# A change to a kernel

A Trainium2 kernel in Tile. Each change is traced through the code before it is run; then its result is given, and at the end why.

## The inputs

From the reference program:

~~~python
D_MODEL = 2048
BATCH = 1
SEQ = 256
DEPTH = 1
HEAD_DIM = 128
ROPE_THETA = 10000.0
Q_BLOCK = 128
NEG_INF = -1e30
FOX_HEADS = 6
NSA_HEADS = 4
CMP_LEN = 32
CMP_STRIDE = 16
CMP_HIDDEN = 256
SLC_LEN = 64
SLC_TOPN = 16
WIN = 512
SLC_FORCE = 1e4
DSA_HEADS = 6
DSA_KV_RANK = 256
IDX_HEADS = 16
IDX_DIM = 64
IDX_TOPK_MAX = 256
D_FF = ((8 * D_MODEL + 3 * 256 - 1) // (3 * 256)) * 256
PLE_DIM = 256
ALPHA = (2 * DEPTH) ** 0.25
BETA = (8 * DEPTH) ** -0.25
IN_COLS = sum(w for _, w in SPLITS)
kernel_name = 'hybrid_fox_nsa_dsa_deepnorm'
_drawn_inputs = setup_inputs
def setup_inputs(seed: int = 0) -> dict:
    key = jax.random.key(seed)
    ks = jax.random.split(key, 24)
    L, D = DEPTH, D_MODEL
    cw = CMP_LEN * HEAD_DIM
    def nrm(k, shape, s):
        return jax.random.normal(k, shape, jnp.float32) * s
    return {
        'x': nrm(ks[0], (BATCH, SEQ, D), 1.0),
        'p': nrm(ks[1], (DEPTH, BATCH, SEQ, PLE_DIM), 1.0),
        'w_in': nrm(ks[2], (L, D, IN_COLS), D ** -0.5),
        'fox_f_bias': 3.0 + nrm(ks[3], (L, FOX_HEADS), 0.5),
        'nsa_pe_k': nrm(ks[4], (L, CMP_LEN, HEAD_DIM), 0.1),
        'nsa_pe_v': nrm(ks[5], (L, CMP_LEN, HEAD_DIM), 0.1),
        'nsa_cmp_k1': nrm(ks[6], (L, cw, CMP_HIDDEN), cw ** -0.5),
        'nsa_cmp_k2': nrm(ks[7], (L, CMP_HIDDEN, HEAD_DIM), CMP_HIDDEN ** -0.5),
        'nsa_cmp_v1': nrm(ks[8], (L, cw, CMP_HIDDEN), cw ** -0.5),
        'nsa_cmp_v2': nrm(ks[9], (L, CMP_HIDDEN, HEAD_DIM), CMP_HIDDEN ** -0.5),
        'dsa_kv_norm': 1.0 + nrm(ks[10], (L, DSA_KV_RANK), 0.02),
        'dsa_kv_up': nrm(ks[11], (L, DSA_KV_RANK, 2 * HEAD_DIM), DSA_KV_RANK ** -0.5),
        'w_br_fox': nrm(ks[12], (L, FOX_HEADS * HEAD_DIM, D), (FOX_HEADS * HEAD_DIM) ** -0.5),
        'w_br_nsa': nrm(ks[13], (L, NSA_HEADS * HEAD_DIM, D), (NSA_HEADS * HEAD_DIM) ** -0.5),
        'w_br_dsa': nrm(ks[14], (L, DSA_HEADS * HEAD_DIM, D), (DSA_HEADS * HEAD_DIM) ** -0.5),
        'w_out': nrm(ks[15], (L, D, D), BETA * D ** -0.5),
        'ln1_g': 1.0 + nrm(ks[16], (L, D), 0.02),
        'ln1_b': nrm(ks[17], (L, D), 0.02),
        'w_ffn_in': nrm(ks[18], (L, D, 2 * D_FF), BETA * D ** -0.5),
        'w_ffn_out': nrm(ks[19], (L, D_FF, D), BETA * D_FF ** -0.5),
        'ln2_g': 1.0 + nrm(ks[20], (L, D), 0.02),
        'ln2_b': nrm(ks[21], (L, D), 0.02),
        'w_ple_in': nrm(ks[22], (L, PLE_DIM, D), BETA * PLE_DIM ** -0.5),
        'w_ple_gate': nrm(ks[23], (L, D, D), D ** -0.5),
    }
def setup_inputs(seed=0):
    import zlib
    import numpy as np
    out = dict(_drawn_inputs(seed))
    spreads = {}
    factors = {'nsa_pe_k': 8.0,
     'nsa_pe_v': 7.818,
     'nsa_cmp_k1': 3.347,
     'nsa_cmp_k2': 3.238,
     'dsa_kv_norm': 8.0,
     'ln1_g': 8.341,
     'ln1_b': 8.123,
     'ln2_g': 8.657,
     'ln2_b': 8.327,
     'fox_f_bias': 3.867}
    for name, (base, spread) in spreads.items():
        noise = np.random.default_rng([zlib.crc32(name.encode()), seed]).standard_normal(out[name].shape)
        drawn = base * np.exp(spread * noise) if base else spread * noise
        out[name] = jnp.asarray(drawn.astype(out[name].dtype))
    for name, factor in factors.items():
        out[name] = (out[name] * factor).astype(out[name].dtype)
    return out
~~~

## The kernel

This version passes the check below. Parts that the changes do not touch are left out, as marked.

~~~python
import math
from contextlib import ExitStack
import numpy as np
import concourse.bass as bass
import concourse.tile as tile
from concourse import mybir
from concourse._compat import with_exitstack
F32 = mybir.dt.float32
F32R = mybir.dt.float32r
AF = mybir.ActivationFunctionType
ALU = mybir.AluOpType
P = 128
S = 256
DM = 2048
KT = DM // P
DFF = 5632
HD = 128
SCALE = HD ** -0.5
ALPHA = 2.0 ** 0.25
NEG = -1e30
BIG = 3e38
NCMP = 15
PSUM = bass.MemoryType.PSUM
# ... lines 24 to 50 left out
def _const_array():
    parts, at = [], 0
    def add(name, a):
        nonlocal at
        full = np.zeros((P, a.shape[1]), np.float32)
        full[: a.shape[0]] = a
        CONST[name] = (at, a.shape[1])
        at += a.shape[1]
        parts.append(full)
    i = np.arange(P)
    causal = np.where(i[None, :] <= i[:, None], 0.0, NEG).astype(np.float32)
    add("ident", np.eye(P, dtype=np.float32))
    add("mask", np.concatenate([causal, np.zeros((P, P), np.float32), causal], 1))
    add("tri", (i[:, None] <= i[None, :]).astype(np.float32))
    def tables(dim):
        inv = np.float32(1.0) / (np.float32(10000.0) ** (np.arange(0, dim, 2, dtype=np.float32) / np.float32(dim)))
        ang = np.arange(S, dtype=np.float32)[:, None] * inv[None, :].astype(np.float32)
        return np.cos(ang).astype(np.float32), np.sin(ang).astype(np.float32)
    c, s = tables(HD)
    for h in range(2):
        add(f"cos{h}", np.concatenate([c[h * P:(h + 1) * P]] * 2, 1))
        add(f"sin{h}", s[h * P:(h + 1) * P])
    ends = np.arange(NCMP) * 16 + 31
    add("cosc", np.concatenate([c[ends]] * 2, 1))
    add("sinc", s[ends])
    c, s = tables(64)
    for h in range(2):
        add(f"icos{h}", np.concatenate([c[h * P:(h + 1) * P]] * 2, 1))
        add(f"isin{h}", s[h * P:(h + 1) * P])
    ok = (ends[None, :] <= np.arange(S)[:, None]).astype(np.float32)
    for h in range(2):
        add(f"cmask{h}", np.where(ok[h * P:(h + 1) * P] > 0, 0.0, NEG).astype(np.float32))
    for h in range(2):
        add(f"cok{h}", ok[h * P:(h + 1) * P])
    add("two", np.concatenate([np.eye(NCMP, dtype=np.float32)] * 2, 0))
    return np.concatenate(parts, 1)
_CONSTS = _const_array()
@with_exitstack
def build(ctx: ExitStack, tc: tile.TileContext, A: dict):
    nc = tc.nc
    PE, DVE, ACT, POOL = nc.tensor, nc.vector, nc.scalar, nc.gpsimd
# ... lines 92 to 106 stand in the diff
        ACT.activation(hi, src, AF.Copy)
        DVE.tensor_sub(lo, src, hi.bitcast(F32))
    def weight_group(src, nk, w):
        raw = wp.tile([P, 1024], F32, name="raw", bufs=3)
        hi = wp.tile([P, 1024], F32R, name="whi")
        lo = wp.tile([P, 1024], F32R, name="wlo")
        n = nk * w
        nc.sync.dma_start(raw[:, :n].rearrange("p (k w) -> p k w", k=nk), src)
# ... lines 115 to 143 stand in the diff
            self.t = []
            for pool in pools:
                self.add(pool)
        def add(self, pool):
            self.t.append(tuple(pool.tile([P, 4, S], F32R, name=f"k4{x}", tag="k4") for x in "hl"))
        def __call__(self, k):
            h, l = self.t[k // 4]
            return h[:, k % 4, :], l[:, k % 4, :]
        def put(self, k, n, half, src, hi_from=None):
            h, l = self.t[k // 4]
# ... lines 154 to 199 stand in the diff
            DVE.tensor_tensor(o3, s3, bc_heads(cos, nh), op=ALU.mult)
            DVE.tensor_tensor(b3[:, :, :h], s3[:, :, h:], bc_heads(sin, nh), op=ALU.mult)
            DVE.tensor_tensor(b3[:, :, h:], s3[:, :, :h], bc_heads(sin, nh), op=ALU.mult)
            DVE.tensor_sub(o3[:, :, :h], o3[:, :, :h], b3[:, :, :h])
# ... lines 204 to 222 stand in the diff
            rr = sm.tile([P, 2], F32, name="rr")
            DVE.reciprocal(rr, rs)
            if gate is not None:
# ... lines 226 to 375 stand in the diff
                    b = blk[j][:, g * 4 + l, :]
# ... lines 377 to 387 stand in the diff
            DVE.tensor_copy(x, pg[:, :32].rearrange("p (n c) -> p n c", n=2)[:, :, :NCMP])
            DVE.tensor_mul(u, x, x)
            DVE.tensor_mul(u, u, x)
            DVE.scalar_tensor_tensor(u, u, 0.044715, x, op0=ALU.mult, op1=ALU.add)
# ... lines 392 to 489 stand in the diff
                if mix is not None:
                    DVE.tensor_add(g[:, h, :], g[:, h, :], mix[:, h, :])
            mix = g
        mixT.add(k4b)
        for h in range(2):
            to_dmajor(mixT, 4 * n, mix[:, h, :], h)
    Y = [[yp.tile([P, 512], F32, name="y") for _ in range(4)] for _ in range(2)]
    mhalf = keep.tile([P, 1], F32, name="mhalf")
    POOL.memset(mhalf, -0.5)
    def residual(n, ps, old, stats):
        for h in range(2):
            DVE.scalar_tensor_tensor(Y[h][n], old(h), ALPHA, ps[h], op0=ALU.mult, op1=ALU.add)
# ... lines 502 to 504 left out
    def params(g, b):
        out = []
        for n in range(4):
            t = g_tile()
            for i, a in enumerate((g, b)):
                nc.gpsimd.dma_start(t[:, i, :], A[a][n * 512:(n + 1) * 512].partition_broadcast(P))
            out.append(t)
        return out
    def layer_norm(stats, gb, T, pool):
        for _ in range(4):
            T.add(pool)
        for h in range(2):
            mv = st.tile([P, 2], F32, name="mv")
            rstd = st.tile([P, 1], F32, name="rstd")
            DVE.bn_aggr(mv, stats[h])
            DVE.tensor_scalar(rstd, mv[:, 1:2], 1e-5, None, op0=ALU.add)
# ... lines 521 to 536 stand in the diff
    hT = Halves()
# ... lines 538 to 544 stand in the diff
        ps = gemm(A["ffn_in"][11 + c], hT, KT, 512)
        actT.add(k4 if 3 <= c < 7 else k4b)
        for h in range(2):
            DVE.tensor_mul(a[:, h, :], a[:, h, :], ps[h])
# ... lines 549 to 555 stand in the diff
    pT = tuple(k4.tile([P, 2, S], F32R, name=f"pT{x}", tag="k4") for x in "hl")
    pr = g_tile()
    nc.sync.dma_start(pr[:, 0, :], A["pT"].rearrange("p k t -> p (k t)"))
# ... lines 559 to 565 stand in the diff
        E.append(e)
# ... lines 567 to 573 stand in the diff
            DVE.tensor_mul(s[:, h, :], s[:, h, :], E[n][:, h, :])
            DVE.tensor_add(s[:, h, :], s[:, h, :], Y[h][n])
            nc.sync.dma_start(A["out"][h, :, n * 512:(n + 1) * 512], s[:, h, :])
def _tiles(w, width):
    k, n = w.shape
    return np.ascontiguousarray(w.reshape(k // P, P, n // width, width).transpose(2, 1, 0, 3))
def _pack(i):
    i = {n: np.asarray(a) for n, a in i.items()}
    w_in = i["w_in"][0]
    d = {}
    for name, cols in CHUNKS.items():
        w = np.concatenate([w_in[:, a:b] for a, b in cols], 1)
        d["att_" + name] = _tiles(w, w.shape[1])[0]
    a, b = _cols("gate")
    d["gate"] = _tiles(w_in[:, a:b], 512)
    for n in ("fox", "nsa", "dsa"):
        d["br_" + n] = _tiles(i["w_br_" + n][0], 512)
    for n in ("out", "ffn_in", "ffn_out", "ple_in", "ple_gate"):
        d["w_out" if n == "out" else n] = _tiles(i["w_" + n][0], 512)
    x = i["x"][0]
    d["x"] = x.reshape(2, P, DM)
    d["xT"] = _tiles(np.ascontiguousarray(x.T), S)[0]
    d["pT"] = _tiles(np.ascontiguousarray(i["p"][0, 0].T), S)[0]
    d["peT"] = np.stack([i["nsa_pe_k"][0].T, i["nsa_pe_v"][0].T], 1)
    d["cmp1"] = np.stack([i[f"nsa_cmp_{n}1"][0].reshape(32, P, 256).transpose(1, 0, 2) for n in "kv"], 0)
    d["cmp2"] = np.stack([i[f"nsa_cmp_{n}2"][0].reshape(2, P, P).transpose(1, 0, 2) for n in "kv"], 1)
    d["kvup"] = i["dsa_kv_up"][0].reshape(2, P, 256).transpose(1, 0, 2)
    for n in ("dsa_kv_norm", "fox_f_bias", "ln1_g", "ln1_b", "ln2_g", "ln2_b"):
        d[n] = i[n][0]
    d["consts"] = _CONSTS
    return {n: np.ascontiguousarray(a) for n, a in d.items()}
def kernel(**inputs):
    import concourse.bacc as bacc
    from concourse.bass_utils import run_bass_kernel_spmd
    nc = bacc.Bacc("TRN2", target_bir_lowering=False, num_devices=1)
    arrays = _pack(inputs)
    A = {n: nc.dram_tensor(n, a.shape, mybir.dt.from_np(a.dtype), kind="ExternalInput").ap() for n, a in arrays.items()}
    A["out"] = nc.dram_tensor("out", (2, P, DM), F32, kind="ExternalOutput").ap()
# ... lines 612 to 615 left out
~~~

## The check

Each version is built for the chip and then run in the instruction-level simulator with its race detector on. The run must end, and the outputs must be finite and agree with the reference within bounds. A version can fail by a data race, a semaphore race, a deadlock, NaN or inf, wrong values, a read of memory that it has not written, or a refusal by the build. The simulator fills memory that was never written with NaN and refuses most reads of bytes that still belong to an earlier tile. Tile gives a tile its slot at its first write; tiles of one tag take their slots in the order in which the code first writes them, while other ready work may be reordered; a deadlock over slots is found when the kernel is built.

## Change 1, to the kernel above

~~~diff
--- before.py
+++ after.py
@@ -92,15 +92,12 @@
     keep = ctx.enter_context(tc.tile_pool(name="keep", bufs=1))
     wp = ctx.enter_context(tc.tile_pool(name="wp", bufs=4))
     k4 = ctx.enter_context(tc.tile_pool(name="k4", bufs=16))
-    gp = ctx.enter_context(tc.tile_pool(name="gp", bufs=5))
+    gp = ctx.enter_context(tc.tile_pool(name="gp", bufs=4))
     acc = ctx.enter_context(tc.tile_pool(name="acc", bufs=4, space=PSUM))
-    tpp = ctx.enter_context(tc.tile_pool(name="tpp", bufs=2, space=PSUM))
-    scp = ctx.enter_context(tc.tile_pool(name="scp", bufs=2, space=PSUM))
+    scp = ctx.enter_context(tc.tile_pool(name="scp", bufs=4, space=PSUM))
     ident = keep.tile([P, P], F32, name="ident")
     def acc_tile():
         return acc.tile([P, 512], F32, name="acc")
-    def tp_tile():
-        return tpp.tile([P, 512], F32, name="tp")
     def sc_tile():
         return scp.tile([P, 512], F32, name="sc")
     def halves(src, hi, lo):
@@ -115,29 +112,46 @@
         halves(raw[:, :n], hi[:, :n], lo[:, :n])
         v = lambda t: t[:, :n].rearrange("p (k w) -> p k w", k=nk)
         return v(hi), v(lo)
-    def gemm(src, X, kt, w, first=1, last=1):
+    side = []
+    def add(gen, *after):
+        task = {"gen": gen, "after": after, "done": False}
+        side.append(task)
+        return task
+    def tick(n=1, width=2):
+        for _ in range(n):
+            ready = [t for t in side if all(u["done"] for u in t["after"])][:width]
+            if not ready:
+                return False
+            t = ready[0]
+            side.remove(t)
+            try:
+                next(t["gen"])
+                side.insert(min(width - 1, len(side)), t)
+            except StopIteration:
+                t["done"] = True
+        return True
+    def gemm(src, X, kt, w, sizes=(), ticks=1):
         ps = [acc_tile() for _ in range(2)]
         nk = 1
         while nk * 2 * w <= 1024 and nk < 8:
             nk *= 2
-        groups = [(k, min(nk, kt - k)) for k in range(0, kt, nk)]
-        ng = len(groups)
-        sizes = [first] + [1] * (ng - first - last) + [last]
-        at = 0
-        for n in sizes:
+        rest, at = list(sizes), 0
+        while at < kt:
             W = []
-            for k0, nk in groups[at:at + n]:
-                W.append((k0, nk) + weight_group(src[:, k0:k0 + nk, :], nk, w))
-            at += n
+            for n in rest.pop(0) if rest else [nk]:
+                n = min(n, kt - at)
+                W.append((at, n) + weight_group(src[:, at:at + n, :], n, w))
+                at += n
             for half in range(2):
                 o = ps[half][:, :w]
                 c = slice(half * P, (half + 1) * P)
-                for k0, nk, hi, lo in W:
-                    for k in range(k0, k0 + nk):
+                for k0, n, hi, lo in W:
+                    for k in range(k0, k0 + n):
                         xh, xl = X(k)
                         PE.matmul(o, xh[:, c], hi[:, k - k0, :], start=(k == 0), stop=False)
                         PE.matmul(o, xl[:, c], hi[:, k - k0, :], start=False, stop=False)
                         PE.matmul(o, xh[:, c], lo[:, k - k0, :], start=False, stop=(k == kt - 1))
+            tick(ticks)
         return ps
     class Halves:
         def __init__(self, *pools):
@@ -154,46 +168,69 @@
             c = slice(half * P, (half + 1) * P)
             halves(src, h[:, k % 4:k % 4 + n, c], l[:, k % 4:k % 4 + n, c])
     def to_dmajor(X, k0, src, half):
-        tp = tp_tile()
+        tp = sc_tile()
         for i in range(4):
             PE.transpose(tp[:, i * P:(i + 1) * P], src[:, i * P:(i + 1) * P], ident)
         X.put(k0, 4, half, tp.rearrange("p (n t) -> p n t", n=4))
+    def g_tile():
+        return gp.tile([P, 2, 512], F32, name="g", tag="g")
+    def gates(n):
+        G = {}
+        for b, name in enumerate(("fox", "nsa", "dsa")):
+            ps = gemm(A["gate"][b * 4 + n], X, KT, 512)
+            G[name] = g_tile()
+            for h in range(2):
+                ACT.activation(G[name][:, h, :], ps[h], AF.Sigmoid)
+        return G
     with ExitStack() as at:
-        ka = at.enter_context(tc.tile_pool(name="ka", bufs=8))
+        ka = at.enter_context(tc.tile_pool(name="ka", bufs=7))
         cp = at.enter_context(tc.tile_pool(name="cp", bufs=1))
         tm = at.enter_context(tc.tile_pool(name="tm", bufs=2))
         sm = at.enter_context(tc.tile_pool(name="sm", bufs=4))
         X = Halves(*[k4] * 4)
-        for g in range(4):
-            raw = wp.tile([P, 1024], F32, name="raw", bufs=3)
-            nc.sync.dma_start(raw, A["xT"][:, g * 4:(g + 1) * 4, :].rearrange("p k t -> p (k t)"))
-            h, l = X.t[g]
-            halves(raw, h.rearrange("p k t -> p (k t)"), l.rearrange("p k t -> p (k t)"))
-        nconst = _CONSTS.shape[1]
-        cst = cp.tile([P, nconst], F32, name="cst")
-        nc.gpsimd.dma_start(cst, A["consts"])
+        x_at = [0]
+        def load_x(k):
+            while x_at[0] <= k:
+                k0 = x_at[0]
+                n = 2 if k0 < 4 else 4
+                raw = wp.tile([P, 4, S], F32, name="raw", bufs=3)
+                nc.sync.dma_start(raw[:, :n, :], A["xT"][:, k0:k0 + n, :])
+                h, l = X.t[k0 // 4]
+                b = slice(k0 % 4, k0 % 4 + n)
+                halves(raw[:, :n, :], h[:, b, :], l[:, b, :])
+                x_at[0] = k0 + n
+        def X_first(k):
+            load_x(k)
+            return X(k)
+        cst = cp.tile([P, _CONSTS.shape[1]], F32, name="cst")
         C = {n: cst[:, a:a + w] for n, (a, w) in CONST.items()}
-        POOL.tensor_copy(ident, C["ident"])
         gkv = cp.tile([P, 256], F32, name="gkv")
-        nc.gpsimd.dma_start(gkv, A["dsa_kv_norm"].partition_broadcast(P))
         fbias = cp.tile([P, 6], F32, name="fbias")
-        nc.gpsimd.dma_start(fbias, A["fox_f_bias"].partition_broadcast(P))
         peT = cp.tile([P, 2, 32], F32, name="peT")
-        nc.gpsimd.dma_start(peT, A["peT"])
         kvup = cp.tile([P, 2, 256], F32, name="kvup")
-        nc.gpsimd.dma_start(kvup, A["kvup"])
         cmp2 = cp.tile([P, 2, 2, P], F32, name="cmp2")
-        nc.gpsimd.dma_start(cmp2, A["cmp2"])
         half_c = cp.tile([P, 2], F32, name="half_c")
-        POOL.memset(half_c, -0.5)
         ones = cp.tile([P, P], F32, name="ones")
-        POOL.memset(ones, 1.0)
+        def load_constants():
+            yield
+            yield
+            yield
+            nc.sync.dma_start(cst, A["consts"])
+            POOL.tensor_copy(ident, C["ident"])
+            POOL.memset(half_c, -0.5)
+            POOL.memset(ones, 1.0)
+            yield
+            nc.sync.dma_start(gkv, A["dsa_kv_norm"].partition_broadcast(P))
+            nc.sync.dma_start(fbias, A["fox_f_bias"].partition_broadcast(P))
+            nc.sync.dma_start(peT, A["peT"])
+            nc.sync.dma_start(kvup, A["kvup"])
+            nc.sync.dma_start(cmp2, A["cmp2"])
         def bc_heads(t, nh):
             return t.unsqueeze(1).broadcast_to([t.shape[0], nh, t.shape[1]])
         def rope(src, nh, d, cos, sin, out):
             n = src.shape[0]
             h = d // 2
-            tb = tm.tile([P, 512], F32, name="rb")
+            tb = tm.tile([P, 512], F32, name="rb", bufs=1)
             s3 = src.rearrange("p (n d) -> p n d", n=nh)
             o3 = out.rearrange("p (n d) -> p n d", n=nh)
             b3 = tb[:n, :nh * d].rearrange("p (n d) -> p n d", n=nh)
@@ -204,19 +241,19 @@
             DVE.tensor_add(o3[:, :, h:], o3[:, :, h:], b3[:, :, h:])
         def transposed(src, dst, copy=None):
             n = src.shape[1] // P
-            tp = tp_tile()
+            tp = sc_tile()
             for i in range(n):
                 PE.transpose(tp[:, i * P:(i + 1) * P], src[:, i * P:(i + 1) * P], ident)
             (copy or ACT.copy)(dst, tp[:, :n * P].rearrange("p (n t) -> p n t", n=n))
-        def softmax(qT, kT, mask, neg_scale, gate=None):
+        def softmax(qT, kT, mask, gate, out):
             ps = sc_tile()
             PE.matmul(ps[:, 0:P], qT[:, 0:P], kT[:, 0:P], start=True, stop=True)
             PE.matmul(ps[:, P:384], qT[:, P:S], kT, start=True, stop=True)
-            p = tm.tile([P, 384], F32, name="p", bufs=3)
+            p = tm.tile([P, 384], F32, name="p")
             nm = sm.tile([P, 2], F32, name="nm")
             rs = sm.tile([P, 2], F32, name="rs")
             for h, c in enumerate((slice(0, P), slice(P, 384))):
-                DVE.tensor_tensor_reduce(p[:, c], ps[:, c], mask[:, c], scale=neg_scale, scalar=BIG,
+                DVE.tensor_tensor_reduce(p[:, c], ps[:, c], mask[:, c], scale=-SCALE, scalar=BIG,
                                          op0=ALU.add, op1=ALU.min, accum_out=nm[:, h:h + 1])
                 ACT.activation(p[:, c], p[:, c], AF.Exp, bias=nm[:, h:h + 1], scale=-1.0,
                                accum_out=rs[:, h:h + 1])
@@ -226,150 +263,171 @@
                 DVE.tensor_mul(rr, rr, gate)
             for h, c in enumerate((slice(0, P), slice(P, 384))):
                 DVE.tensor_scalar(p[:, c], p[:, c], rr[:, h:h + 1], None, op0=ALU.mult)
-            tp = tp_tile()
+            yield
+            tp = sc_tile()
             for i in range(3):
                 PE.transpose(tp[:, i * P:(i + 1) * P], p[:, i * P:(i + 1) * P], ident)
-            pT = tm.tile([P, 384], F32, name="pT")
-            ACT.copy(pT, tp[:, :384])
-            return pT
+            ACT.copy(out, tp[:, :384])
+        def probs():
+            return tm.tile([P, 384], F32, name="pT")
         def values(po, v, pT, start, stop):
             PE.matmul(po[:, 0:S], v(0), pT[:, 0:S], start=start, stop=False)
             PE.matmul(po[:, P:S], v(1), pT[:, S:384], start=False, stop=stop)
         def put_o(hl, po):
             halves(po[:, :S], *hl)
-        def chunk(name):
+        def chunk(name, **kw):
             w = sum(b - a for a, b in CHUNKS[name])
-            return gemm(A["att_" + name], X, KT, w)
-        ps = chunk("c1")
+            return gemm(A["att_" + name], kw.pop("x", X), KT, w, **kw)
+        hs = [slice(0, P), slice(P, S)]
         nsT = ka.tile([P, 4, S], F32, name="nsT", tag="ka")
         dkT = ka.tile([P, 4, S], F32, name="dkT", tag="ka")
-        nT = ka.tile([P, 4, S], F32, name="nT", tag="ka")
         vt = ka.tile([P, 2, 512], F32, name="vt", tag="ka")
         ssq = cp.tile([P, 2], F32, name="ssq")
-        junk = tm.tile([P, 512], F32, name="ra")
-        for h in range(2):
-            ACT.activation(junk[:, :256], ps[h][:, :256], AF.Square, accum_out=ssq[:, h:h + 1])
         rms = cp.tile([P, 2], F32, name="rms")
-        DVE.tensor_scalar(rms, ssq, 1.0 / 256.0, 1e-6, op0=ALU.mult, op1=ALU.add)
-        POOL.tensor_tensor(rms, rms, half_c, op=ALU.pow)
-        for h in range(2):
-            t = tm.tile([P, 512], F32, name="ra")
-            DVE.scalar_tensor_tensor(t[:, :256], ps[h][:, :256], rms[:, h:h + 1], gkv, op0=ALU.mult, op1=ALU.mult)
-            ACT.copy(t[:, 256:], ps[h][:, 256:])
-            tp = tp_tile()
-            for i in range(4):
-                PE.transpose(tp[:, i * P:(i + 1) * P], t[:, i * P:(i + 1) * P], ident)
-            tv = tp.rearrange("p (n t) -> p n t", n=4)
-            hs = slice(h * P, (h + 1) * P)
-            ACT.copy(nT[:, 0:2, hs], tv[:, 0:2, :])
-            DVE.tensor_copy(nsT[:, 2:4, hs], tv[:, 2:4, :])
-        for h in range(2):
-            hs = slice(h * P, (h + 1) * P)
-            pk = sc_tile()
-            for k in range(2):
-                PE.matmul(pk[:, :256], nT[:, k, hs], kvup[:, k, :], start=(k == 0), stop=(k == 1))
-            t = tm.tile([P, 512], F32, name="ra")
-            rope(pk[:, :P], 1, P, C[f"cos{h}"], C[f"sin{h}"], t[:, :P])
-            ACT.copy(vt[:, h, 256:384], pk[:, P:256])
-            transposed(t[:, :P], dkT[:, 2:3, hs])
-        blk = []
-        for j in range(2):
-            raw = nsT[:, 2 + j, :]
-            win = bass.AP(tensor=raw.tensor, offset=raw.offset, ap=[list(raw.ap[0]), [1, 32], [16, NCMP]])
-            a = tm.tile([P, 32, NCMP], F32, name="ra")
-            DVE.tensor_tensor(a, win, peT[:, j, :].unsqueeze(2).broadcast_to([P, 32, NCMP]), op=ALU.add)
-            b = ka.tile([P, 32, 2 * NCMP], F32R, name=f"blk{j}", tag="ka")
-            halves(a, b[:, :, :NCMP], b[:, :, NCMP:])
-            blk.append(b)
-        ps = chunk("sm")
         zs = cp.tile([P, 2, 98], F32, name="zs")
         g_nsa = cp.tile([P, 12, 2], F32, name="g_nsa")
         cum = cp.tile([P, 2, 6], F32, name="cum")
         lf = cp.tile([P, 4, 2, 6], F32, name="lf")
-        for h in range(2):
-            hs = slice(h * P, (h + 1) * P)
-            ACT.copy(zs[:, h, :], ps[h][:, :98])
-            t = tm.tile([P, 512], F32, name="ra")
-            rope(zs[:, h, :64], 1, 64, C[f"icos{h}"], C[f"isin{h}"], t[:, :64])
-            POOL.tensor_copy(t[:, 64:128], t[:, :64])
-            transposed(t[:, :P], dkT[:, 3:4, hs])
-            DVE.tensor_add(lf[:, 0, h, :], zs[:, h, 80:86], fbias)
-        DVE.tensor_scalar(zs[:, :, 64:80], zs[:, :, 64:80], 1.0 / 32.0, None, op0=ALU.mult)
-        ACT.activation(g_nsa, zs[:, :, 86:98].rearrange("p h g -> p g h"), AF.Sigmoid)
-        ACT.activation(lf[:, 1], lf[:, 0], AF.Abs)
-        ACT.activation(lf[:, 2], lf[:, 1], AF.Exp, scale=-1.0)
-        ACT.activation(lf[:, 2], lf[:, 2], AF.Ln, bias=1.0)
-        DVE.scalar_tensor_tensor(lf[:, 3], lf[:, 0], 0.0, lf[:, 2], op0=ALU.min, op1=ALU.subtract)
-        pc = sc_tile()
-        PE.matmul(pc[:, 0:6], C["tri"], lf[:, 3, 0, :], start=True, stop=True)
-        PE.matmul(pc[:, 6:12], ones, lf[:, 3, 0, :], start=True, stop=False)
-        PE.matmul(pc[:, 6:12], C["tri"], lf[:, 3, 1, :], start=False, stop=True)
-        DVE.tensor_scalar(cum, pc[:, :12].rearrange("p (h n) -> p h n", h=2), math.sqrt(HD), None, op0=ALU.mult)
-        iq = []
-        for name in ("c2", "c3"):
-            ps = chunk(name)
-            q = ka.tile([P, 4, S], F32, name="iq", tag="ka")
-            for h in range(2):
-                t = tm.tile([P, 512], F32, name="ra")
-                rope(ps[h], 8, 64, C[f"icos{h}"], C[f"isin{h}"], t)
-                transposed(t, q[:, :, h * P:(h + 1) * P])
-            iq.append(q)
         sel = cp.tile([P, 384], F32, name="sel")
         work = cp.tile([P, 384], F32, name="work")
-        POOL.tensor_copy(work, C["mask"])
-        for j in range(8):
-            q = iq[j // 4][:, j % 4, :]
-            for e in range(2):
-                r = slice(e * 64, (e + 1) * 64)
-                head = 2 * j + e
-                pi = sc_tile()
-                PE.matmul(pi[:, 0:P], q[r, 0:P], dkT[r, 3, 0:P], start=True, stop=True)
-                PE.matmul(pi[:, P:384], q[r, P:S], dkT[r, 3, :], start=True, stop=True)
-                t = tm.tile([P, 512], F32, name="ra")
-                ACT.activation(t[:, :384], pi[:, :384], AF.Relu)
-                for h, c in enumerate((slice(0, P), slice(P, 384))):
-                    DVE.scalar_tensor_tensor(work[:, c], t[:, c], zs[:, h, 64 + head:65 + head], work[:, c],
-                                             op0=ALU.mult, op1=ALU.add)
-        m8 = sm.tile([P, 8], F32, name="m8")
-        for c in (slice(0, P), slice(P, 384)):
-            for r in range(8):
-                DVE.max(m8, work[:, c])
-                DVE.match_replace(out=work[:, c], in_to_replace=m8, in_values=work[:, c], imm_value=-BIG)
-        DVE.tensor_scalar(sel, work, -2e38, NEG, op0=ALU.is_gt, op1=ALU.mult)
-        DVE.tensor_tensor(sel, sel, C["mask"], op=ALU.min)
-        O = Halves(*[k4] * 4)
-        O_nsa, O_fox, O_dsa = (lambda k: O(k)), (lambda k: O(4 + k)), (lambda k: O(10 + k))
-        vd = lambda b: vt[:, b, 256:384]
-        def dsa_head(n, qT):
-            pT = softmax(qT, dkT[:, 2, :], sel, -SCALE)
-            po = sc_tile()
-            values(po, vd, pT, True, True)
-            put_o(O_dsa(n), po)
-        ps = chunk("c4")
-        dq = ka.tile([P, 4, S], F32, name="dq", tag="ka")
-        for h in range(2):
-            t = tm.tile([P, 512], F32, name="ra")
-            rope(ps[h], 4, P, C[f"cos{h}"], C[f"sin{h}"], t)
-            transposed(t, dq[:, :, h * P:(h + 1) * P])
-        for n in range(4):
-            dsa_head(n, dq[:, n, :])
-        ps = chunk("c5")
-        for h in range(2):
-            hs = slice(h * P, (h + 1) * P)
-            t = tm.tile([P, 512], F32, name="ra")
-            rope(ps[h], 4, P, C[f"cos{h}"], C[f"sin{h}"], t)
-            tp = tp_tile()
-            for i in range(4):
-                PE.transpose(tp[:, i * P:(i + 1) * P], t[:, i * P:(i + 1) * P], ident)
-            tv = tp.rearrange("p (n t) -> p n t", n=4)
-            ACT.copy(dkT[:, 0:2, hs], tv[:, 0:2, :])
-            DVE.tensor_copy(nsT[:, 0:2, hs], tv[:, 2:4, :])
-        for n in range(2):
-            dsa_head(4 + n, dkT[:, n, :])
         cmpv = cp.tile([NCMP, P], F32, name="cmpv")
         cmpk = cp.tile([P, NCMP], F32, name="cmpk")
-        for j in range(2):
-            ph = acc_tile()
+        pc8 = cp.tile([P, 8, NCMP], F32, name="pc8")
+        mx = cp.tile([P, 3, 8], F32, name="mx")
+        O = Halves(*[k4] * 4)
+        blk = [None, None]
+        R = {}
+        def ra():
+            return tm.tile([P, 512], F32, name="ra", bufs=4)
+        def rc():
+            return tm.tile([P, P], F32, name="rc")
+        def after_c1(ps):
+            junk = ra()
+            for h in range(2):
+                ACT.activation(junk[:, :256], ps[h][:, :256], AF.Square, accum_out=ssq[:, h:h + 1])
+            DVE.tensor_scalar(rms, ssq, 1.0 / 256.0, 1e-6, op0=ALU.mult, op1=ALU.add)
+            POOL.tensor_tensor(rms, rms, half_c, op=ALU.pow)
+            ts = []
+            for h in range(2):
+                t = ra()
+                DVE.scalar_tensor_tensor(t[:, :256], ps[h][:, :256], rms[:, h:h + 1], gkv, op0=ALU.mult, op1=ALU.mult)
+                ACT.copy(t[:, 256:], ps[h][:, 256:])
+                ts.append(t)
+            yield
+            nT = ka.tile([P, 4, S], F32, name="nT", tag="ka")
+            for h in range(2):
+                tp = sc_tile()
+                for i in range(4):
+                    PE.transpose(tp[:, i * P:(i + 1) * P], ts[h][:, i * P:(i + 1) * P], ident)
+                tv = tp.rearrange("p (n t) -> p n t", n=4)
+                ACT.copy(nT[:, 0:2, hs[h]], tv[:, 0:2, :])
+                DVE.tensor_copy(nsT[:, 2:4, hs[h]], tv[:, 2:4, :])
+                yield
+            for h in range(2):
+                pk = sc_tile()
+                for k in range(2):
+                    PE.matmul(pk[:, :256], nT[:, k, hs[h]], kvup[:, k, :], start=(k == 0), stop=(k == 1))
+                t = rc()
+                rope(pk[:, :P], 1, P, C[f"cos{h}"], C[f"sin{h}"], t[:, :P])
+                ACT.copy(vt[:, h, 256:384], pk[:, P:256])
+                yield
+                transposed(t[:, :P], dkT[:, 2:3, hs[h]])
+            for j in range(2):
+                raw = nsT[:, 2 + j, :]
+                win = bass.AP(tensor=raw.tensor, offset=raw.offset, ap=[list(raw.ap[0]), [1, 32], [16, NCMP]])
+                a = ra()[:, :32 * NCMP].rearrange("p (l c) -> p l c", l=32)
+                DVE.tensor_tensor(a, win, peT[:, j, :].unsqueeze(2).broadcast_to([P, 32, NCMP]), op=ALU.add)
+                b = ka.tile([P, 32, 2 * NCMP], F32R, name=f"blk{j}", tag="ka")
+                halves(a, b[:, :, :NCMP], b[:, :, NCMP:])
+                blk[j] = b
+                yield
+        def after_sm(ps):
+            ts = []
+            for h in range(2):
+                ACT.copy(zs[:, h, :], ps[h][:, :98])
+                t = rc()
+                rope(zs[:, h, :64], 1, 64, C[f"icos{h}"], C[f"isin{h}"], t[:, :64])
+                POOL.tensor_copy(t[:, 64:128], t[:, :64])
+                ts.append(t)
+                DVE.tensor_add(lf[:, 0, h, :], zs[:, h, 80:86], fbias)
+            DVE.tensor_scalar(zs[:, :, 64:80], zs[:, :, 64:80], 1.0 / 32.0, None, op0=ALU.mult)
+            ACT.activation(g_nsa, zs[:, :, 86:98].rearrange("p h g -> p g h"), AF.Sigmoid)
+            ACT.activation(lf[:, 1], lf[:, 0], AF.Abs)
+            ACT.activation(lf[:, 2], lf[:, 1], AF.Exp, scale=-1.0)
+            ACT.activation(lf[:, 2], lf[:, 2], AF.Ln, bias=1.0)
+            DVE.scalar_tensor_tensor(lf[:, 3], lf[:, 0], 0.0, lf[:, 2], op0=ALU.min, op1=ALU.subtract)
+            yield
+            for h in range(2):
+                transposed(ts[h][:, :P], dkT[:, 3:4, hs[h]])
+            yield
+            pc = sc_tile()
+            PE.matmul(pc[:, 0:6], C["tri"], lf[:, 3, 0, :], start=True, stop=True)
+            PE.matmul(pc[:, 6:12], ones, lf[:, 3, 0, :], start=True, stop=False)
+            PE.matmul(pc[:, 6:12], C["tri"], lf[:, 3, 1, :], start=False, stop=True)
+            DVE.tensor_scalar(cum, pc[:, :12].rearrange("p (h n) -> p h n", h=2), math.sqrt(HD), None, op0=ALU.mult)
+        def queries(ps, nh, d, dst):
+            w = nh * d
+            pre = "i" if d == 64 else ""
+            ts = []
+            for h in range(2):
+                t = ra()
+                rope(ps[h][:, :w], nh, d, C[f"{pre}cos{h}"], C[f"{pre}sin{h}"], t[:, :w])
+                ts.append(t)
+            yield
+            for h in range(2):
+                transposed(ts[h][:, :w], dst(h))
+                yield
+        def key_queries(ps):
+            ts = []
+            for h in range(2):
+                t = ra()
+                rope(ps[h], 4, P, C[f"cos{h}"], C[f"sin{h}"], t)
+                ts.append(t)
+            yield
+            for h in range(2):
+                tp = sc_tile()
+                for i in range(4):
+                    PE.transpose(tp[:, i * P:(i + 1) * P], ts[h][:, i * P:(i + 1) * P], ident)
+                tv = tp.rearrange("p (n t) -> p n t", n=4)
+                ACT.copy(dkT[:, 0:2, hs[h]], tv[:, 0:2, :])
+                DVE.tensor_copy(nsT[:, 0:2, hs[h]], tv[:, 2:4, :])
+                yield
+        def index_scores(i, q):
+            if i == 0:
+                POOL.tensor_copy(work, C["mask"])
+            for j in range(4):
+                ts = []
+                for e in range(2):
+                    r = slice(e * 64, (e + 1) * 64)
+                    pi = sc_tile()
+                    PE.matmul(pi[:, 0:P], q[r, j, 0:P], dkT[r, 3, 0:P], start=True, stop=True)
+                    PE.matmul(pi[:, P:384], q[r, j, P:S], dkT[r, 3, :], start=True, stop=True)
+                    t = tm.tile([P, 384], F32, name="ri")
+                    ACT.activation(t[:, :384], pi[:, :384], AF.Relu)
+                    head = 2 * (4 * i + j) + e
+                    for h, c in enumerate((slice(0, P), slice(P, 384))):
+                        DVE.scalar_tensor_tensor(work[:, c], t[:, c], zs[:, h, 64 + head:65 + head], work[:, c],
+                                                 op0=ALU.mult, op1=ALU.add)
+                yield
+        def choose():
+            m8 = sm.tile([P, 8], F32, name="m8")
+            for c in (slice(0, P), slice(P, 384)):
+                for r in range(8):
+                    DVE.max(m8, work[:, c])
+                    DVE.match_replace(out=work[:, c], in_to_replace=m8, in_values=work[:, c], imm_value=-BIG)
+                    if r % 4 == 3:
+                        yield
+            DVE.tensor_scalar(sel, work, -2e38, NEG, op0=ALU.is_gt, op1=ALU.mult)
+            DVE.tensor_tensor(sel, sel, C["mask"], op=ALU.min)
+        def dsa_head(n, qT):
+            pT = probs()
+            yield from softmax(qT, dkT[:, 2, :], sel, None, pT)
+            yield
+            po = sc_tile()
+            values(po, lambda b: vt[:, b, 256:384], pT, True, True)
+            put_o(O(10 + n), po)
+        def compress(j):
+            ph = sc_tile()
             for g in range(8):
                 hi, lo = weight_group(A["cmp1"][j, :, g * 4:(g + 1) * 4, :], 4, 256)
                 for l in range(4):
@@ -377,11 +435,13 @@
                     first, last = g == 0 and l == 0, g == 7 and l == 3
                     PE.matmul(ph[:2 * NCMP, :256], b, hi[:, l, :], start=first, stop=False)
                     PE.matmul(ph[:2 * NCMP, :256], b, lo[:, l, :], start=False, stop=last)
-            hs = tm.tile([2 * NCMP, 256], F32, name="ra")
-            ACT.copy(hs, ph[:2 * NCMP, :256])
+                yield
+            hid = tm.tile([2 * NCMP, 256], F32, name="hid", bufs=1)
+            ACT.copy(hid, ph[:2 * NCMP, :256])
+            yield
             pg = sc_tile()
             for n in range(2):
-                PE.matmul(pg[:, n * 16:n * 16 + NCMP], hs[:, n * P:(n + 1) * P], C["two"][:2 * NCMP, :],
+                PE.matmul(pg[:, n * 16:n * 16 + NCMP], hid[:, n * P:(n + 1) * P], C["two"][:2 * NCMP, :],
                           start=True, stop=True)
             x = sm.tile([P, 2, NCMP], F32, name="gx")
             u = sm.tile([P, 2, NCMP], F32, name="gu")
@@ -392,98 +452,132 @@
             ACT.activation(u, u, AF.Tanh, scale=math.sqrt(2.0 / math.pi))
             DVE.tensor_scalar(u, u, 1.0, 0.5, op0=ALU.add, op1=ALU.mult)
             DVE.tensor_mul(u, u, x)
+            yield
             pv = sc_tile()
             for n in range(2):
                 PE.matmul(pv[:NCMP, :P], u[:, n, :], cmp2[:, j, n, :], start=(n == 0), stop=(n == 1))
             if j == 1:
                 DVE.tensor_copy(cmpv, pv[:NCMP, :P])
-            else:
-                t = tm.tile([P, 512], F32, name="ra")
-                rope(pv[:NCMP, :P], 1, P, C["cosc"][:NCMP, :], C["sinc"][:NCMP, :], t[:NCMP, :P])
-                tp = tp_tile()
-                PE.transpose(tp[:, :NCMP], t[:NCMP, :P], ident[:NCMP, :NCMP])
-                DVE.tensor_copy(cmpk, tp[:, :NCMP])
-        ps6 = chunk("c6")
-        nq = ka.tile([P, 4, S], F32, name="nq", tag="ka")
-        for h in range(2):
-            t = tm.tile([P, 512], F32, name="ra")
-            rope(ps6[h][:, :384], 3, P, C[f"cos{h}"], C[f"sin{h}"], t[:, :384])
-            transposed(t[:, :384], nq[:, 0:3, h * P:(h + 1) * P])
-        ps7 = chunk("c7")
-        for h in range(2):
-            t = tm.tile([P, 512], F32, name="ra")
-            rope(ps7[h][:, :P], 1, P, C[f"cos{h}"], C[f"sin{h}"], t[:, :P])
-            transposed(t[:, :P], nq[:, 3:4, h * P:(h + 1) * P])
-            ACT.copy(vt[:, h, 0:256], ps7[h][:, P:384])
-        pcs = sc_tile()
-        pv8 = pcs[:, :128].rearrange("p (n c) -> p n c", c=16)
-        for n in range(4):
-            for h in range(2):
-                PE.matmul(pv8[:, 2 * n + h, :NCMP], nq[:, n, h * P:(h + 1) * P], cmpk, start=True, stop=True)
-        pc8 = cp.tile([P, 8, NCMP], F32, name="pc8")
-        mx = cp.tile([P, 3, 8], F32, name="mx")
-        for h in range(2):
-            DVE.tensor_tensor(pc8[:, h::2, :], pv8[:, h::2, :NCMP], bc_heads(C[f"cmask{h}"], 4), op=ALU.add)
-        DVE.tensor_reduce(mx[:, 0], pc8, axis=mybir.AxisListType.X, op=ALU.max)
-        DVE.tensor_tensor(pc8, pc8, mx[:, 0].unsqueeze(2).broadcast_to([P, 8, NCMP]), op=ALU.subtract)
-        ACT.activation(pc8, pc8, AF.Exp, scale=SCALE)
-        DVE.tensor_reduce(mx[:, 1], pc8, axis=mybir.AxisListType.X, op=ALU.add)
-        DVE.reciprocal(mx[:, 2], mx[:, 1])
-        DVE.tensor_tensor(mx[:, 2].rearrange("p (n h) -> p n h", h=2), mx[:, 2].rearrange("p (n h) -> p n h", h=2),
-                          g_nsa[:, 0::3, :], op=ALU.mult)
-        DVE.tensor_tensor(pc8, pc8, mx[:, 2].unsqueeze(2).broadcast_to([P, 8, NCMP]), op=ALU.mult)
-        for h in range(2):
-            DVE.tensor_tensor(pc8[:, h::2, :], pc8[:, h::2, :], bc_heads(C[f"cok{h}"], 4), op=ALU.mult)
-        for n in range(4):
-            pa = softmax(nq[:, n, :], nsT[:, 0, :], C["mask"], -SCALE, g_nsa[:, 3 * n + 1, :])
-            pb = softmax(nq[:, n, :], nsT[:, 1, :], C["mask"], -SCALE, g_nsa[:, 3 * n + 2, :])
-            tp = tp_tile()
-            for h in range(2):
-                PE.transpose(tp[:NCMP, h * P:(h + 1) * P], pc8[:, 2 * n + h, :], ident)
+                return
+            t = rc()
+            rope(pv[:NCMP, :P], 1, P, C["cosc"][:NCMP, :], C["sinc"][:NCMP, :], t[:NCMP, :P])
+            yield
+            tp = sc_tile()
+            PE.transpose(tp[:, :NCMP], t[:NCMP, :P], ident[:NCMP, :NCMP])
+            DVE.tensor_copy(cmpk, tp[:, :NCMP])
+        def compressed_probs(nq):
+            pv8 = sc_tile()[:, :128].rearrange("p (n c) -> p n c", c=16)
+            for n in range(4):
+                for h in range(2):
+                    PE.matmul(pv8[:, 2 * n + h, :NCMP], nq[:, n, hs[h]], cmpk, start=True, stop=True)
+            for h in range(2):
+                DVE.tensor_tensor(pc8[:, h::2, :], pv8[:, h::2, :NCMP], bc_heads(C[f"cmask{h}"], 4), op=ALU.add)
+            DVE.tensor_reduce(mx[:, 0], pc8, axis=mybir.AxisListType.X, op=ALU.max)
+            DVE.tensor_tensor(pc8, pc8, mx[:, 0].unsqueeze(2).broadcast_to([P, 8, NCMP]), op=ALU.subtract)
+            ACT.activation(pc8, pc8, AF.Exp, scale=SCALE)
+            DVE.tensor_reduce(mx[:, 1], pc8, axis=mybir.AxisListType.X, op=ALU.add)
+            DVE.reciprocal(mx[:, 2], mx[:, 1])
+            m2 = mx[:, 2].rearrange("p (n h) -> p n h", h=2)
+            DVE.tensor_tensor(m2, m2, g_nsa[:, 0::3, :], op=ALU.mult)
+            DVE.tensor_tensor(pc8, pc8, mx[:, 2].unsqueeze(2).broadcast_to([P, 8, NCMP]), op=ALU.mult)
+            for h in range(2):
+                DVE.tensor_tensor(pc8[:, h::2, :], pc8[:, h::2, :], bc_heads(C[f"cok{h}"], 4), op=ALU.mult)
+            yield
+        def nsa_head(n, nq):
+            pa, pb = probs(), probs()
+            yield from softmax(nq[:, n, :], nsT[:, 0, :], C["mask"], g_nsa[:, 3 * n + 1, :], pa)
+            yield
+            yield from softmax(nq[:, n, :], nsT[:, 1, :], C["mask"], g_nsa[:, 3 * n + 2, :], pb)
+            tp = sc_tile()
+            for h in range(2):
+                PE.transpose(tp[:NCMP, hs[h]], pc8[:, 2 * n + h, :], ident)
             pcT = tm.tile([NCMP, S], F32, name="pcT")
             DVE.tensor_copy(pcT, tp[:NCMP, :S])
+            yield
             po = sc_tile()
             values(po, lambda b: vt[:, b, 0:P], pa, True, False)
             values(po, lambda b: vt[:, b, P:256], pb, False, False)
             PE.matmul(po[:, :S], cmpv, pcT, start=False, stop=True)
-            put_o(O_nsa(n), po)
-        for n in range(6):
-            ps = chunk(f"f{n}")
-            t = tm.tile([P, 2, 256], F32, name="ra")
-            fq = ka.tile([P, 4, S], F32, name="fq", tag="ka")
+            put_o(O(n), po)
+        def fox_head(n, ps):
+            t = tm.tile([P, 2, 256], F32, name="rf")
+            fq = ka.tile([P, 3, S], F32, name="fq", bufs=2)
             fv = fq[:, 2, :].rearrange("p (h d) -> p h d", h=2)
             for h in range(2):
                 ACT.copy(t[:, h, :], ps[h][:, :256])
                 ACT.copy(fv[:, h, :], ps[h][:, 256:384])
-                transposed(t[:, h, :], fq[:, 0:2, h * P:(h + 1) * P])
-            tp = tp_tile()
-            for h in range(2):
-                PE.transpose(tp[:, h * P:(h + 1) * P], cum[:, h, n:n + 1].to_broadcast([P, P]), ident)
+            yield
+            for h in range(2):
+                transposed(t[:, h, :], fq[:, 0:2, hs[h]])
+            tp = sc_tile()
+            for h in range(2):
+                PE.transpose(tp[:, hs[h]], cum[:, h, n:n + 1].to_broadcast([P, P]), ident)
             bias = tm.tile([P, 384], F32, name="fb")
             DVE.scalar_tensor_tensor(bias[:, :P], tp[:, :P], cum[:, 0, n:n + 1], C["mask"][:, :P],
                                      op0=ALU.subtract, op1=ALU.add, reverse0=True)
             DVE.scalar_tensor_tensor(bias[:, P:], tp[:, :S], cum[:, 1, n:n + 1], C["mask"][:, P:],
                                      op0=ALU.subtract, op1=ALU.add, reverse0=True)
-            pT = softmax(fq[:, 0, :], fq[:, 1, :], bias, -SCALE)
+            yield
+            pT = probs()
+            yield from softmax(fq[:, 0, :], fq[:, 1, :], bias, None, pT)
+            yield
             po = sc_tile()
             values(po, lambda b: fv[:, b, :], pT, True, True)
-            put_o(O_fox(n), po)
+            put_o(O(4 + n), po)
+        def run(gen, *after):
+            next(gen)
+            return add(gen, *after)
+        T = {}
+        lc = add(load_constants())
+        ps = chunk("c1", x=X_first, sizes=[[1], [1]])
+        while not lc["done"]:
+            tick()
+        T["c1"] = run(after_c1(ps))
+        ps = chunk("sm")
+        T["sm"] = run(after_sm(ps))
+        iq = []
+        for i in range(2):
+            ps = chunk(f"c{2 + i}")
+            q = ka.tile([P, 4, S], F32, name="iq", tag="ka")
+            T[f"q{i}"] = run(queries(ps, 8, 64, lambda h, q=q: q[:, :, hs[h]]))
+            T[f"i{i}"] = add(index_scores(i, q), T[f"q{i}"], T["sm"])
+        T["choose"] = add(choose(), T["i0"], T["i1"])
+        T["k"] = add(compress(0), T["c1"])
+        ps = chunk("c4")
+        dq = ka.tile([P, 4, S], F32, name="dq", tag="ka")
+        T["dq"] = run(queries(ps, 4, P, lambda h: dq[:, :, hs[h]]))
+        for n in range(4):
+            add(dsa_head(n, dq[:, n, :]), T["dq"], T["choose"], T["c1"])
+        T["v"] = add(compress(1), T["k"])
+        ps = chunk("c5")
+        T["kq"] = run(key_queries(ps))
+        for n in range(2):
+            add(dsa_head(4 + n, dkT[:, n, :]), T["kq"], T["choose"])
+        ps = chunk("c6")
+        nq = ka.tile([P, 4, S], F32, name="nq", tag="ka")
+        T["nq"] = run(queries(ps, 3, P, lambda h: nq[:, 0:3, hs[h]]))
+        ps = chunk("c7")
+        for h in range(2):
+            ACT.copy(vt[:, h, 0:256], ps[h][:, P:384])
+        T["nq3"] = run(queries(ps, 1, P, lambda h: nq[:, 3:4, hs[h]]))
+        T["pc"] = add(compressed_probs(nq), T["nq"], T["nq3"], T["k"])
+        for n in range(4):
+            add(nsa_head(n, nq), T["pc"], T["kq"], T["v"])
+        for n in range(6):
+            ps = chunk(f"f{n}")
+            run(fox_head(n, ps))
+        G0 = gates(0)
+        while tick():
+            pass
     k4b = ctx.enter_context(tc.tile_pool(name="k4b", bufs=14))
     yp = ctx.enter_context(tc.tile_pool(name="yp", bufs=8))
     st = ctx.enter_context(tc.tile_pool(name="st", bufs=2))
-    def g_tile():
-        return gp.tile([P, 2, 512], F32, name="g", tag="g")
     mixT = Halves()
     for n in range(4):
-        G = {}
-        for b, name in enumerate(("fox", "nsa", "dsa")):
-            ps = gemm(A["gate"][b * 4 + n], X, KT, 512)
-            G[name] = g_tile()
-            for h in range(2):
-                ACT.activation(G[name][:, h, :], ps[h], AF.Sigmoid)
+        G = gates(n) if n else G0
         mix = None
-        for name, kt, Ob in (("dsa", 6, O_dsa), ("nsa", 4, O_nsa), ("fox", 6, O_fox)):
-            ps = gemm(A["br_" + name][n], Ob, kt, 512)
+        for name, kt, k0 in (("dsa", 6, 10), ("nsa", 4, 0), ("fox", 6, 4)):
+            ps = gemm(A["br_" + name][n], lambda k: O(k0 + k), kt, 512)
             g = G[name]
             for h in range(2):
                 DVE.tensor_mul(g[:, h, :], g[:, h, :], ps[h])
@@ -521,16 +615,15 @@
             POOL.tensor_tensor(rstd, rstd, mhalf, op=ALU.pow)
             for n in range(4):
                 y = Y[h][n]
-                DVE.tensor_scalar(y, y, mv[:, 0:1], rstd, op0=ALU.subtract, op1=ALU.mult)
-                DVE.tensor_mul(y, y, gb[n][:, 0, :])
-                DVE.tensor_add(y, y, gb[n][:, 1, :])
+                DVE.scalar_tensor_tensor(y, y, mv[:, 0:1], gb[n][:, 0, :], op0=ALU.subtract, op1=ALU.mult)
+                DVE.scalar_tensor_tensor(y, y, rstd, gb[n][:, 1, :], op0=ALU.mult, op1=ALU.add)
                 to_dmajor(T, 4 * n, y, h)
     stats = new_stats()
     gb = None
     for n in range(4):
-        xt = g_tile()
-        nc.gpsimd.dma_start(xt, A["x"][:, :, n * 512:(n + 1) * 512].rearrange("h p c -> p h c"))
-        ps = gemm(A["w_out"][n], mixT, KT, 512, last=3 if n == 3 else 1)
+        xt = wp.tile([P, 2, 512], F32, name="raw", bufs=3)
+        nc.sync.dma_start(xt, A["x"][:, :, n * 512:(n + 1) * 512].rearrange("h p c -> p h c"))
+        ps = gemm(A["w_out"][n], mixT, KT, 512, sizes=[[2]] * 5 + [[2, 2, 2]] if n == 3 else ())
         residual(n, ps, lambda h: xt[:, h, :], stats)
         if n == 1:
             gb = params("ln1_g", "ln1_b")
@@ -538,7 +631,7 @@
     layer_norm(stats, gb, hT, k4)
     actT = Halves()
     for c in range(11):
-        ps = gemm(A["ffn_in"][c], hT, KT, 512, first=3 if c == 0 else 1)
+        ps = gemm(A["ffn_in"][c], hT, KT, 512, sizes=[[2, 2, 2]] if c == 0 else ())
         a = g_tile()
         for h in range(2):
             ACT.activation(a[:, h, :], ps[h], AF.Silu)
@@ -549,7 +642,7 @@
             to_dmajor(actT, 4 * c, a[:, h, :], h)
     stats = new_stats()
     for n in range(4):
-        ps = gemm(A["ffn_out"][n], actT, 44, 512, last=3 if n == 3 else 1)
+        ps = gemm(A["ffn_out"][n], actT, 44, 512, sizes=[[2]] * 19 + [[2, 2, 2]] if n == 3 else ())
         residual(n, ps, lambda h: Y[h][n], stats)
         if n == 1:
             gb = params("ln2_g", "ln2_b")
@@ -559,7 +652,7 @@
     halves(pr[:, 0, :], pT[0].rearrange("p k t -> p (k t)"), pT[1].rearrange("p k t -> p (k t)"))
     E = []
     for n in range(4):
-        ps = gemm(A["ple_in"][n], lambda k: (pT[0][:, k, :], pT[1][:, k, :]), 2, 512, first=1, last=0)
+        ps = gemm(A["ple_in"][n], lambda k: (pT[0][:, k, :], pT[1][:, k, :]), 2, 512)
         e = k4b.tile([P, 2, 512], F32, name="ple", tag="k4")
         for h in range(2):
             ACT.copy(e[:, h, :], ps[h])
@@ -567,7 +660,7 @@
     h2T = Halves()
     layer_norm(stats, gb, h2T, k4)
     for n in range(4):
-        ps = gemm(A["ple_gate"][n], h2T, KT, 512, first=3 if n == 0 else 1, last=3 if n == 3 else 1)
+        ps = gemm(A["ple_gate"][n], h2T, KT, 512, sizes=([[2, 2, 2]] + [[2]] * 2 if n == 0 else [[2]] * 5 + [[2, 2, 2]]) if n in (0, 3) else ())
         s = g_tile()
         for h in range(2):
             ACT.activation(s[:, h, :], ps[h], AF.Sigmoid)
~~~

### Trace

1. Hunks in order.
- Pools: `gp` 5→4, `tpp` removed, `scp` 2→4; PSUM stays 4+4 = 8 banks.
- `add`/`tick` scheduler; `gemm` takes `sizes` and ticks after each group.
- `to_dmajor`, `transposed`, `softmax` transpose into tag `sc`; `gates(n)` factored out.
- `ka` 8→7; `load_x` lazy; constants loaded on the sync queue from a generator; `rb` bufs=1; `p` 3→2; `ra` bufs=4; new tags `rc`, `ri`, `hid`, `rf`, `fq`.
- Attention rewritten as generators; `gates(0)` moved inside.
- `layer_norm` in two instructions; `xt` on tag `raw`; `sizes` at later gemms.

2. `gemm` indices. For w=512, nk=2. `[[2]]*5+[[2,2,2]]` covers 10+6=16; `[[2]]*19+[[2,2,2]]` covers 38+6=44; `ple_gate` n=0 covers 6+4, then defaults to 16. Three groups in one W hold three of four `whi`/`wlo` slots. `start=(k == 0)` and `stop` remain right.

3. Tick counts. Widths (`CHUNKS` is left out, inferred from use): c1 has 1+1+7 = 9 ticks. sm (w=98, nk=8) has 2. c2 to c5 have 8 each. c6, c7 and f0 to f5 (w=384, nk=2) have 8 each. `gates(0)` has 24.

4. Constants before first read? `load_constants` finishes at tick 5 of c1, before `after_c1` reads `half_c`, `gkv`, `ident`. `load_x` loads k 0-1, 2-3, then fours, each before `X(k)` is read.

5. Late writes by tasks. `tick` runs the first ready task and reinserts it at index 1. Is each read emitted after its write?
- sm ticks: c1 step 1 (nT h0), step 2 (nT h1). Then `run(after_sm)`; side=[c1,sm].
- c2 ticks: c1 s3 (pk0, `rc`), sm transposes, c1 s4, sm done (`cum`), c1 s5 (dkT2 h1, blk0), s6 (blk1), done at tick 7; tick 8 idle.
- `rc` has two slots. `after_sm` wrote both; c1 s3 asks for a third before the PE transposes that free them are emitted. Emitted before those transposes on PE: the `pk` matmuls, which need no `rc`. The rope into the new `rc` waits on DVE; the sm transposes need only earlier DVE/POOL writes, `ACT.copy` and an `sc` slot. No cycle: pk0 holds one of four `sc` slots.
- c3 ticks: q0 ×3, then i0 ×5 (four steps, stop). Done.
- After c3 side=[q1,i1,choose,k]. c4 ticks: q1, then side=[i1,q1,choose,k]; q1 again, again (done, tick 3); side=[i1,choose,k]: i1 → [choose,i1,k]; i1 ×4 more, done at tick 8.
- Then side=[choose,k,dq,d0..d3,v]. c5 ticks: choose→[k,choose], alternating: choose 4 steps, k 4 steps.

6. Tag `ka`, 7 slots. First writes: nT, nsT (c1 s1), vt, dkT, blk0, blk1 = 6; nT frees after s4. iq0 makes 6, iq1 7 (iq0 frees after i0), dq. After c4: nsT, vt, dkT, blk0, blk1, dq = 6; nq makes 7. Fits.

7. c6 ticks. side=[choose,k,dq,d0,d1,d2,d3,v,kq,d4,d5]. t1: choose done. side=[k,dq,...]. t2 k5→[dq,k]; t3 dq1; t4 k6; t5 dq2; t6 k7; t7 dq done → [k,d0,...]; t8 k8 → [d0,k,d1..]. `ph` holds one `sc` slot since c5.

8. Tag `ra`, 4 slots. dq's two `ts` are written after c4 and read at c6 t3, t5. kq's two are written after c5; that makes 4. After c6, `run(queries)` for nq writes two more, taking dq's freed slots. After c7, nq3 asks for two more. Are kq's or nq's freed by then? That needs the c7 ticks.

9. c7 ticks. side=[d0,k,d1,d2,d3,v,kq,d4,d5,nq].
- t1 d0 a (softmax to yield) → [k,d0]; t2 k (`hid`); t3 d0 b (pT write); t4 k (gelu); t5 d0 c: it continues past the bare `yield`. Count of d0: step a ends in softmax's yield, step b ends at the bare yield, step c does values and stops. So t5 finishes d0 → [k,d1,...]; t6 k (pv, rope) → [d1,k]; t7 d1 a → [k,d1]; t8 k done → [d1,d2,d3,v,kq,...].
- kq has not run. All four `ra` slots hold kq's and nq's tiles, whose transposes are not emitted. nq3's ropes read c7's `acc` tiles and wait for an `ra` slot.

10. Is that a cycle? The ropes' first write waits for kq's transposes, emitted later. Slots are given at first write and other ready work may be reordered, so the kq transposes can run early if their own needs are met. They need `ident`, kq's `ts`, and an `sc` tile; `sc` tiles are first written in code order. So every `sc` tile emitted before kq's must be written first, and four slots must turn over.

11. Order of `sc` tiles after nq3. f0 ticks: d1 b, d2 a, d1 c, d2 b, d3 a, d2 c, d3 b; side then: after d2 done [d3,v,kq]; check: t1 d1b→[d2,d1]; t2 d2a→[d1,d2]; t3 d1 done→[d2,d3]; t4 d2b→[d3,d2]; t5 d3a; t6 d2 done→[d3,v]; t7 d3b→[v,d3]; t8 v1 (`ph`, `weight_group`). f1: d3 done→[v,kq]; v2; kq1; v3; kq2. So kq's transposes follow `compress(1)`'s `ph`, whose first matmul needs a `weight_group` emitted after all eight of f0's weight groups.

12. Weight tags. `whi`/`wlo` have 4 slots, first written in code order, so f0's eight groups must be written first, and five of them consumed by f0's matmuls. f0 needs two `acc` tiles. `acc` has 4 slots: c7 holds 2; c6's two were read by nq's ropes, which had slots, so they free. f0 runs. `ph` for v gets written, d3's `po` follows, kq1's `tp` needs only an `sc` slot. kq transposes then free two `ra` slots. WAR on `dkT[:, 0:2]` is absent, d4/d5 read later. f1 stalls on `acc` only until f0's copies to `rf`/`fq`, which are free tags. Does any earlier `sc` user need `rb` after nq3's rope? `rb` is written after the rope's first instruction; no rope lies between nq3 and kq in code. The cycle does not close, provided DVE work is reordered past the waiting rope, as stated.

13. Tag `pT`, 2 slots; `nsa_head` takes `pa, pb` both, and width 2 interleaves two tasks. f1: t1 d3 done, v2, kq1, v3, kq2, v4, kq done (t7) →[v,d4,d5,nq,nq3,pc,n0..n3,fox0..]; t8 v5. Later d4, d5, v, nq, nq3, pc finish; the four nsa heads precede the fox tasks and become ready together once pc and v are done.

14. Tags `rf` and `fq`, 2 slots each. fox0 and fox1 fill them after f0, f1. fox2's copies after f2 wait for fox0's transposes, queued behind d4, d5, v, nq, nq3, pc and the four nsa heads. f2 ticks: d4a, v6, d4b, v7, d4 done, v8, d5a, v(hid). f3: d5b, v(gelu), d5 done, v done, nq, nq3, nq, nq3. f2 holds two `acc` slots unread, f3 takes the other two and its copies also wait. f4 finds no `acc` slot. f4 ticks use `sc` but no weights, so they could be hoisted. f4: nq done, nq3 done, then pc becomes first ready, ahead of fox0: pc→[n0,pc,...]; ready [pc,fox0]: pc done; n0, n1 now alternate.

15. nsa interleave. n0 a (softmax a), n1 a, n0 b: writes n0.pa (slot 1); n1 b: writes n1.pa (slot 2); n0 c: scores for pb; n1 c; n0 d: `ACT.copy(out, tp[:, :384])` writes n0.pb and needs a third `pT` slot. n0.pa is read only by `values(po, ..., pa, True, False)` in n0 e, whose `po` is a `sc` tile. Can it run without pb? `po` comes in code after n0 d's two `tp` and n1 d's two `tp`. n0 d's first `tp` is held until pb is written; second frees after `pcT`; n1 d's first is held, second frees via the second `pcT` slot. Two `sc` slots stay for n0's `po`: the pa matmuls run, freeing pa, so pb is written. This turns over if reordered.

16. Fox tasks then run in order; `fq`, `rf` free as fox0 ends, with no weights or `acc` needed. `p` and `fb` have two slots for two live tasks. `gp`=4: `params` takes all four at n=1; `xt` left the tag. In `ffn_out`, four `gb` for ln2 are held until `layer_norm`, but `pr = g_tile()` comes before it: `pr` is a fifth tile of tag `g`.

17. Does `pr` close a cycle? It needs a slot freed by `layer_norm`'s reads of `gb[n]` at h=1. `layer_norm` h=0 calls `to_dmajor`, writing `h2T` in pool `k4` tag `k4`, first written after `pT`, which `halves(pr...)` writes. The h=1 DVE instructions on `Y[1][n]` need only stats, `st` (2 slots) and `gb`, not h=0's transposes. They can run, freeing `gb`; then `pr`, `pT`, `h2T` follow. No hard cycle.

18. `layer_norm`: ((y−mean)·g)·rstd+b equals the old value. `lambda k: O(k0 + k)` is used within its iteration. The SBUF sum is not formed here; `gp` and `ka` save 8 KiB while `ra`, `rf`, `fq`, `ri`, `rc` add about 18 KiB.

19. Forecast. No hard cycle is found; several slot shortages (`ra`, `rf`/`fq`, `pT`, `pr`) resolve only by reordering. The riskiest is n0.pb's write, closed by the pa matmuls on `po` having a free `sc` slot. A pass is expected, with a build deadlock the main risk.

Verdict before the run: it passes the check (chance of passing: 50 in 100).

### Result

The version passed the check.

## Why change 1 passed

A near version deadlocked:

~~~text
DeadlockException: Deadlock detected!
Tile ra_1671 (needed by I-1672, InstTensorCopy from kernel.py::438) is waiting for a slot of tag 'ra' (without tag= or offset=, a tile's tag is its name) of pool 'tm' (bufs=4); all of that tag's slots are held by ra_1373, ra_1380, ra_1604, ra_1611.
Tile acc_2069 (needed by I-2077, InstMatmult from kernel.py::151) is waiting for a slot of tag 'acc' (without tag= or offset=, a tile's tag is its name) of pool 'acc' (bufs=4); all of that tag's slots are held by acc_1618, acc_1619, acc_1847, acc_1848.
[cut]
~~~

From that version to this one (the hunks that bear on the fault; 10 others are left out):

~~~diff
--- before.py
+++ after.py
@@ -435,5 +437,5 @@
                     PE.matmul(ph[:2 * NCMP, :256], b, lo[:, l, :], start=False, stop=last)
                 yield
-            hid = ra()[:2 * NCMP, :256]
+            hid = tm.tile([2 * NCMP, 256], F32, name="hid", bufs=1)
             ACT.copy(hid, ph[:2 * NCMP, :256])
             yield
@@ -458,5 +460,5 @@
                 DVE.tensor_copy(cmpv, pv[:NCMP, :P])
                 return
-            t = ra()
+            t = rc()
             rope(pv[:NCMP, :P], 1, P, C["cosc"][:NCMP, :], C["sinc"][:NCMP, :], t[:NCMP, :P])
             yield
@@ -499,6 +501,6 @@
             put_o(O(n), po)
         def fox_head(n, ps):
-            t = tm.tile([P, 2, 256], F32, name="ra", bufs=4)
-            fq = ka.tile([P, 4, S], F32, name="fq", tag="ka")
+            t = tm.tile([P, 2, 256], F32, name="rf")
+            fq = ka.tile([P, 3, S], F32, name="fq", bufs=2)
             fv = fq[:, 2, :].rearrange("p (h d) -> p h d", h=2)
             for h in range(2):
~~~

The tight place is tag `ra`, four slots. From the end of c6 until f1's third tick, all four hold the roped tiles of `key_queries` and of nq's `queries`, whose transposes are emitted later and need `sc` tiles. The deciding rule comes from the check's description of Tile, not a skill page: tiles of one tag are first written in code order. So no `sc` tile ahead of kq's transposes may depend on a new `ra` tile for its first write.

`hid = tm.tile([2 * NCMP, 256], F32, name="hid", bufs=1)` keeps this. The near version had `hid = ra()[:2 * NCMP, :256]`, written at c7's second tick. By the hunk's numbering, the message's line 438 is `ACT.copy(hid, ph[:2 * NCMP, :256])`, so the waiting `ra_1671` is `hid`; the four holders are likely kq's and nq's pairs. `pg`'s matmuls read `hid`, and `pg` precedes kq's `tp` in `sc` order: a cycle. `acc_2069` is likely f1's tile, blocked by c7's and f0's pairs, whose readers also wrote into `ra`.

The `t = rc()` in `compress` and the `rf` tile in `fox_head` remove two more waits for an `ra` slot (not run separately). nq3's ropes still wait for `ra`, but no `sc` tile before kq's depends on them. In the original kernel each `ra` tile's readers were emitted before the next chunk. The pass settles nothing about the chip.

The trace in hindsight. Steps 8 to 12 decided it: they found `ra` full after c6 and showed kq's transposes reachable through `sc` order and f0's weights. Step 9 passed `hid` and the rope in `compress` without noting that their separate tags keep that path open, and step 19 ranked `pT` as riskiest; the near run points at `ra`. The result settles the open doubts: the shortages of `ra`, `rf`/`fq`, `pT` and `pr` resolve by reordering, and SBUF fits. Step 3, and every tick count after it, rested on widths inferred for the left-out `CHUNKS`; step 17 on the left-out `new_stats`; step 18 left the space total unformed.

To carry over. When generators interleave work so that tiles of one tag stay live across yields, find the stretch where that tag is full and check every new tile of the tag requested there. None may feed the first write of a PSUM tile that comes, in its own tag's code order, before the instructions that free a slot for it.
